# A change to a kernel

A Trainium2 kernel in raw Bass. Each change is traced through the code before it is run; then its result is given, and at the end why.

## The inputs

From the reference program:

~~~python
D_MODEL = 1024
BATCH = 1
SEQ = 256
DEPTH = 2
CHUNK = 64
MEM_LEN = 256
Q_BLOCK = 128
RMS_EPS = 1e-6
NEG_INF = -1e30
FOX_HEAD_DIM = 64
FOX_HEADS = (D_MODEL // 2) // FOX_HEAD_DIM
DIFF_QK_DIM = 64
DIFF_V_DIM = 2 * DIFF_QK_DIM
DIFF_HEADS = (D_MODEL // 2) // DIFF_V_DIM
ATTN_IN_WIDTH = 3 * FOX_HEADS * FOX_HEAD_DIM + FOX_HEADS + DIFF_HEADS * (4 * DIFF_QK_DIM + DIFF_V_DIM)
MLSTM_HEADS = 4
MLSTM_V_DIM = D_MODEL // MLSTM_HEADS
MLSTM_QK_DIM = MLSTM_V_DIM // 2
MLSTM_CONV = 4
MLSTM_IN_WIDTH = 2 * MLSTM_HEADS * MLSTM_QK_DIM + 2 * MLSTM_HEADS * MLSTM_V_DIM + 2 * MLSTM_HEADS
XATTN_HEADS = 4
XATTN_HEAD_DIM = D_MODEL // XATTN_HEADS
D_FF = 256 * math.ceil(8 * D_MODEL / 3 / 256)
FFN_CONV = 3
N_EVEN = (DEPTH + 1) // 2
N_ODD = DEPTH // 2
GRID_W = 64
CTX_LEN = 256
ROPE_BASE = 10000.0
EPS = 1e-6
MLA_HEADS = 8
MLA_NOPE = 64
MLA_ROPE = 32
MLA_QK = MLA_NOPE + MLA_ROPE
MLA_V = 64
MLA_Q_RANK = 384
MLA_KV_RANK = 256
GQA_HEADS = 8
GQA_KV_HEADS = 2
def setup_inputs(seed=0):
    out = dict(first_inputs(seed))
    for name, value in second_inputs(seed + 1).items():
        if name != "x":
            out[name + "_2"] = value
    return out
def setup_inputs(seed=0):
    import zlib
    import numpy as np
    out = dict(_drawn_inputs(seed))
    spreads = {}
    factors = {'mix_norm': 2.738,
     'xattn_norm': 8.0,
     'mem_norm': 8.0,
     'ffn_norm': 3.289,
     'diff_lk1': 8.0,
     'diff_lq2': 8.0,
     'diff_subln': 5.982,
     'mlstm_b_i': 64.0,
     'mlstm_head_norm': 8.0,
     'ffn_conv_b': 3.367,
     'final_norm': 2.994,
     'ctx_2': 3.317,
     'b_mod_2': 4.074,
     'g_norm1_2': 8.0,
     'g_norm2_2': 6.572,
     'g_cq_2': 8.0,
     'g_ckv_2': 8.0,
     'g_qn_mla_2': 8.0,
     'g_kn_mla_2': 8.0,
     'g_qn_gqa_2': 8.0,
     'g_kn_gqa_2': 8.0,
     'conv_b_2': 8.0}
    for name, (base, spread) in spreads.items():
        noise = np.random.default_rng([zlib.crc32(name.encode()), seed]).standard_normal(out[name].shape)
        drawn = base * np.exp(spread * noise) if base else spread * noise
        out[name] = __import__('jax').numpy.asarray(drawn.astype(out[name].dtype))
    for name, factor in factors.items():
        out[name] = (out[name] * factor).astype(out[name].dtype)
    return out
~~~

## The kernel

This version passes the check below. Parts that the changes do not touch are left out, as marked.

~~~python
from contextlib import ExitStack
import numpy as np
import concourse.bass as bass
from concourse import mybir
F32 = mybir.dt.float32
ALU = mybir.AluOpType
ACT = mybir.ActivationFunctionType
AX_X = mybir.AxisListType.X
P = 128
D = 1024
DK = D // P
T = 256
# ... lines 13 to 26 left out
def cut(tiles, size=4 * DK):
    return [tiles[i:i + size] for i in range(0, len(tiles), size)]
def weight_stages():
    st = []
    kv0, kv1 = "xattn_wkv0", "xattn_wkv1"
    st.append(("memkv0", cut(down_tiles(kv0, DK, range(8)) + wide_tiles(kv0, DK, D)
                             + wide_tiles(kv0, DK, D + 512))))
# ... lines 34 to 36 left out
    st.append(("memv0", [wide_tiles(kv1, DK, D)]))
# ... lines 38 to 47 left out
    st.append(("memv1", [wide_tiles(kv1, DK, D + 512)]))
# ... lines 49 to 53 left out
    for l in range(2):
# ... lines 55 to 66 left out
        for t in range(4):
            for b, name in enumerate((f"w_br_mla_2{l}", f"w_br_gqa_2{l}", f"w_four_2{l}")):
                g0, g1 = [down_tiles(w, DK, [2 * t + i], col=1952 + b * D) for i in range(2)]
# ... lines 70 to 75 left out
def ffn_stages(s, up, down):
    tiles = []
    for m in range(FM):
        g, u = down_tiles(up, DK, [m]), down_tiles(up, DK, [m], col=FF)
        tiles += g[0::2] + g[1::2] + u[0::2] + u[1::2]
    return [(f"up{s}", cut(tiles)), (f"down{s}", cut(down_tiles(down, FM, range(8)), 2 * FM))]
MOD_TILES = 6 * DK
def slab_table():
    table, at = [], 0
    for stage, slabs in weight_stages():
        for tiles in slabs:
            assert len(tiles) <= SLOT_TILES
            table.append((stage, tiles, at))
            at += len(tiles) * P * P
    return table, at
def small_columns():
# ... lines 92 to 104 left out
    sizes["subln"] = 1
# ... lines 106 to 130 left out
    at, out = 0, {}
    for n, c in sizes.items():
        out[n] = (at, c)
        at += c
    return out, at
EPS_OF = {"plain": 0, "subln": 1, "q_mla": 2, "q_gqa": 3, "one": 4}
# ... lines 137 to 139 left out
EPS_VALUE = {"plain": EPS, "subln": EPS * SUBLN_SCALE, "q_mla": EPS * MLA_QK, "q_gqa": EPS * GQA, "one": 1.0}
class Counts:
# ... lines 142 to 144 left out
    def tick(self, sem, *label):
        self.value[sem] = self.value.get(sem, 0) + 1
        assert label not in self.found, label
# ... lines 148 to 156 left out
    def of(self, *label, turn=0, back=0):
        if self.known is None:
            return self.handles["tensor_done"], 1
        sem, value, per_turn = self.known[label]
        return self.handles[sem], value + (turn - back) * per_turn if per_turn else value
    def loop(self, eng, start, turns):
        return Loop(self, eng, start, turns)
class Loop:
# ... lines 165 to 167 left out
        self.before = dict(self.c.value)
# ... lines 169 to 171 left out
    def __exit__(self, *a):
        self.fori.__exit__(*a)
        c = self.c
        per = {s: v - self.before.get(s, 0) for s, v in c.value.items()}
# ... lines 176 to 181 left out
def two_blocks(nc, x_in, mem_in, ctx_in, c_in, small_in, weights_in, mod_in, out, known):
    table, _ = slab_table()
    cols, n_small = small_columns()
    first_slab = {}
    for g, (stage, _, _) in enumerate(table):
        first_slab.setdefault(stage, g)
    with ExitStack() as ctx:
        def sb(name, shape):
# ... lines 190 to 196 stand in the diff
        tick, of = C.tick, C.of
        TD, SD, VD, GD = "tensor_done", "scalar_done", "vector_done", "gpsimd_done"
# ... lines 199 to 204 left out
        arena = sb("arena", [P, ARENA])
# ... lines 206 to 219 left out
        def area(at, *shape):
            n = int(np.prod(shape))
            v = arena[:, at:at + n]
            names = " ".join("abc"[:len(shape)])
            return v.rearrange(f"p ({names}) -> p {names}", **{"abc"[i]: shape[i] for i in range(1, len(shape))}) \
                if len(shape) > 1 else v
        MEM = SQ[:, :, T:2 * T]
        MEMN = [area(10240, DK, T), XN[:, :, T:2 * T]]
        KM = [area(0, DK, T), X[:, :, T:2 * T]]
        VM = [area(2048, DK, T), SQ[:, :, T:2 * T]]
        Q1 = area(4096, DK, T)
        K1 = area(6144, DK, T)
        V1 = area(8192, 2, 1024)
        O1 = area(10240, DK, T)
        OG = area(12288, DK, T)
# ... lines 235 to 241 stand in the diff
        QN = area(0, 4, 512)
        QR = area(2048, 2, 512)
        KN = area(3072, 4, 512)
        KR = area(5120, 2, 512)
        KRAW = area(6144, 512)
        spare = [area(6656, 3, 512), area(17920, 3, 512)]
# ... lines 248 to 252 left out
        VA = area(8192, 4, 512)
        QG = area(10240, 4, 512)
        KG = area(12288, 512)
        VG = area(12800, 4, P)
        FR = area(13312, 4, 512)
        OM = area(15360, 4, 512)
        OQ = area(17408, 4, 512)
        OF = SQ[:, 0:4, :]
        CQ = area(15360, 3, 512)
        CKV = area(16896, 2, 512)
        AB = spare[0][:, 0:2, :].rearrange("p r (l e) -> p r l e", l=2)
        Y = area(0, 8, 512)
# ... lines 265 to 268 left out
        def col(name, i=0, lo=0, hi=P):
            a, n = cols[name]
            assert i < n
# ... lines 272 to 283 left out
        def lend(bank, *labels):
            lent[bank] = list(labels)
        class Stream:
            slab, tile = 0, 0
        def next_tiles(pe, n=1):
            g, t = Stream.slab, Stream.tile
            if g == 0 and t == 0:
                pe.wait_ge(sems["landed_first"], 16)
            elif g == 0 and t == DK:
                pe.wait_ge(sems["landed_second"], 16)
            elif t == 0 or (g == 0 and t == 2 * DK):
                pe.wait_ge(sems[f"landed{g % 2}"], 16 * (g // 2 + 1))
            assert t + n <= len(table[g][1])
            Stream.tile += n
            return slots[g % 2][:, t * P:(t + n) * P]
        def used(mm):
            if Stream.tile == len(table[Stream.slab][1]):
# ... lines 301 to 310 left out
        def tensor_norm(pe, s, units, first=0, end=None):
            for u, un in list(enumerate(units))[first:end]:
# ... lines 313 to 317 left out
                n = sum(len(chunks_of(j)) for j in pieces)
# ... lines 319 to 345 left out
        def scalar_norm(act, s, units, after=()):
# ... lines 347 to 375 left out
        def vector_norm(dve, s, units, outs=True):
            for u, un in enumerate(units):
# ... lines 378 to 381 left out
                inv = un.get("spare", PTR[0:un["parts"], u % 2, 0:un["n"]])
# ... lines 383 to 405 left out
        def norm_x(s, src, dst, gain, ready, segs, shift=None, scale=1.0, span=None):
# ... lines 407 to 414 left out
            return [dict(pieces=pieces, parts=P, ones=ones, n=n, scale=1.0 / D, eps="plain", outs=outs,
                         ready=ready, ring=2)]
        def tensor_linear(pe, s, jobs, j0=0):
            for j, job in enumerate(jobs, j0):
                claim(pe, job["bank"])
                last = len(job["groups"]) - 1
                for i, (o, terms) in enumerate(job["groups"]):
                    for k, (lhs, rhs, label) in enumerate(terms):
                        if label is not None and j == 0 and i == 0:
                            pe.wait_ge(*of(*label))
                        for need in job.get("needs", {}).get((i, k), []):
# ... lines 426 to 440 left out
                        if i == last and k == len(terms) - 1:
                            if streams:
                                finish(mm, s, "job", j)
                            else:
                                mm.then_inc(*tick(TD, s, "job", j))
                        elif streams:
                            used(mm)
                    if i == 0 and "between" in job:
                        job["between"](pe)
                lend(job["bank"], *[(s, "read", j, r) for r in range(len(job["reads"]))])
                if "then" in job:
                    job["then"](pe)
        def reads_linear(eng, sem, which, s, jobs, j0=0):
            for j, job in enumerate(jobs, j0):
                waited = False
                for r, (w, op) in enumerate(job["reads"]):
                    if w != which:
                        continue
                    if not waited:
                        eng.wait_ge(*of(s, "job", j))
                        for label in job.get("after", []):
# ... lines 462 to 465 left out
        def conv_spec(block, segs):
            n = T * len(segs)
            taps = [(1, -1), (0, -2)] if block == "a" else [(0, -1), (2, 1)]
# ... lines 469 to 488 stand in the diff
                    vector_mod_product(dve, w, c[:, g, :, :], MOD[:, 0, n, g:g + 1], w if g else MODP)\
# ... lines 490 to 495 stand in the diff
        def vector_mod_end(dve, l, n, last):
            for label in last:
# ... lines 498 to 512 left out
        for q in range(MOD_TILES):
            LATE[3 + q // 4 if q < 16 else 7 + (q - 16) // 7 if q < 30 else 9 + (q - 30) // 6].append(q)
        def vector_late_tile(dve, q):
            w = late_slots[q % 2]
            dve.wait_ge(sems[f"late_landed{q % 2}"], 16 * (q // 2 + 1))
# ... lines 518 to 531 left out
        P1C, U2, U3, CU = area(13312, T), area(13568, T), area(13824, T), area(14080, 2 * T)
# ... lines 533 to 564 left out
        def tensor_up_seven(pe, s, norm, segs):
# ... lines 566 to 569 left out
            assert Stream.slab == g0 and Stream.tile == 0
            def first(i):
                slot, landed = w_slab(s, i, None)
                pe.wait_ge(sems[f"landed{slot}"], landed)
# ... lines 574 to 587 left out
            def body(i, turn, m):
# ... lines 589 to 596 left out
                if not odd:
                    pe.wait_ge(sems[f"landed{slot}"], landed)
# ... lines 599 to 743 left out
        def gpsimd_up_seven(pool, s, n, early=None):
            def weight_sums(i, turn):
# ... lines 746 to 750 left out
                if not odd or (turn is None and i == 0):
                    pool.wait_ge(sems[f"landed{slot}"], landed)
# ... lines 753 to 772 left out
        D_S1 = [area(14592 + KH * P * i, KH * P) for i in range(2)]
# ... lines 774 to 777 left out
        def d_token_sums(n):
# ... lines 779 to 782 left out
            return [[(0, KH, XN_TILES[:, 0:KH, :])], [(0, KH, area(11264, KH, T))],
                    [(0, 8, area(17408, 8, T)), (8, KH, PR_TILES[:, 0:3, :])],
                    [(0, 5, PR_TILES[:, 3:8, :]), (5, 10, XN_TILES[:, KH:16, :]), (10, KH, area(14080, 1, T))]]
# ... lines 786 to 789 left out
        def d_slab(s, p):
            g = first_slab[f"down{s}"] + p
            return slots[g % 2], sems[f"landed{g % 2}"], 16 * (g // 2 + 1)
# ... lines 793 to 803 left out
        def tensor_down_seven(pe, s, pairs, n, then=None):
# ... lines 805 to 808 left out
            for p in range(pairs):
                assert Stream.slab == first_slab[f"down{s}"] + p and Stream.tile == 0
# ... lines 811 to 840 left out
                lend(d_bank(p, "p4"), (d, "read", 2 * p + 1, 0))
                pe.wait_ge(*of(d, "s4", p))
                product("p3", a12, lambda k: b[1][1][:, k, :]).then_inc(*tick(TD, "slab", Stream.slab))
# ... lines 844 to 850 stand in the diff
            _, (b21, b22) = d_hidden(n)
            t1, t2, t3, t4 = d_token_sums(n)
            u2, u3, c22 = D_U2[:, 0:h], D_U3[:, 0:h], D_C22[:, 0:h]
# ... lines 854 to 863 left out
            for p in range(pairs):
# ... lines 865 to 914 left out
                dve.wait_ge(*of(d, "c21", p))
                add_to_x(p, 1, 0, ps["p4"]).then_inc(*tick(VD, d, "read", 2 * p + 1, 0))
# ... lines 917 to 923 stand in the diff
            slot, landed, value = d_slab(s, p)
            a11, _, a21, a22 = d_quarters(slot)
# ... lines 926 to 940 left out
        def tensor_attention(pe, s, units, ready=(), midway=None):
            for label in ready:
                pe.wait_ge(*of(*label))
            def scores(u):
# ... lines 945 to 947 left out
                for label in un.get("ready", []):
# ... lines 949 to 967 left out
            def values(u):
                un = units[u]
                bank = OBANK + un["out"] % 2
                if un["out_first"]:
                    claim(pe, bank)
                pe.wait_ge(*of(s, "probs_t", u))
                for r0, r1, c0, c1, v, t0, a, z in un["values"]:
                    mm = pe.matmul(PS[r0:r1, bank, c0:c1], v, PTR[:, u % 2, t0:t0 + c1 - c0],
                                   start=a, stop=z, skip_group_check=True)
                mm.then_inc(*tick(TD, s, "values", u))
                if un["out_last"]:
                    lend(bank, (s, "out", un["out"]))
            for u in range(len(units) + LAG + 1):
# ... lines 981 to 986 left out
                if u > LAG:
                    values(u - LAG - 1)
        def scalar_attention(act, s, units, midway=None):
# ... lines 990 to 1008 left out
            def output(u):
                un = units[u]
                if un["out_last"]:
                    act.wait_ge(*of(s, "values", u))
# ... lines 1013 to 1021 left out
        def vector_attention(dve, s, units):
# ... lines 1023 to 1074 left out
            def copy_t(u):
                un = units[u]
                dve.wait_ge(*of(s, "turned", u))
                if u >= 2:
                    dve.wait_ge(*of(s, "values", u - 2))
# ... lines 1080 to 1097 left out
        def tensor_pairs(pe, s, units, ready, early=None, late=None):
# ... lines 1099 to 1118 left out
            def values(u):
                un = units[u]
                bank = 6 + un["out"] % 2
                if un["out_first"]:
                    claim(pe, bank)
                for i in range(2):
                    pe.wait_ge(*of(s, "probs_t", u, i))
                for i, r0, r1, c0, c1, v, t0, a, z in un["values"]:
                    mm = pe.matmul(PS[r0:r1, bank, c0:c1], v, PT[u % 2][:, i, t0:t0 + c1 - c0], start=a, stop=z,
                                   skip_group_check=True)
                mm.then_inc(*tick(TD, s, "values", u))
                if un["out_last"]:
                    lend(bank, (s, "out", un["out"]))
            for u in range(len(units) + 4):
# ... lines 1133 to 1136 left out
                if u >= 4:
                    values(u - 4)
# ... lines 1139 to 1142 left out
        def scalar_pairs(act, s, units, early=()):
# ... lines 1144 to 1159 left out
            def output(u):
                un = units[u]
                if un["out_last"]:
                    act.wait_ge(*of(s, "values", u))
                    act.activation(un["dst"], PS[:, 6 + un["out"] % 2, 0:T], ACT.Copy)\
                        .then_inc(*tick(SD, s, "out", un["out"]))
            def copy_t(u):
                act.wait_ge(*of(s, "turned", u, 1))
                if u >= 2:
                    act.wait_ge(*of(s, "values", u - 2))
# ... lines 1170 to 1180 left out
        def vector_pairs(dve, s, units):
# ... lines 1182 to 1223 left out
            def copy_t(u):
                dve.wait_ge(*of(s, "turned", u, 0))
                if u >= 2:
                    dve.wait_ge(*of(s, "values", u - 2))
# ... lines 1228 to 1293 left out
        def add(**parts):
            for e, f in parts.items():
                prog[e].append(f)
        def add_norm(s, units, after=()):
# ... lines 1298 to 1321 left out
            job["then"] = lambda pe: tensor_norm(pe, s, units)
# ... lines 1323 to 1373 left out
        def add_out_halves(s, rhs, ready, k_tiles, last, gate, norms, x_at, part=seg, seven=None):
# ... lines 1375 to 1378 left out
            def tensor(pe):
                if seven:
                    tensor_down_seven(pe, *seven)
                if not seven:
                    w = next_tiles(pe, first * k_tiles)
                    for k0 in (0, k_tiles - 4):
                        for m in range(first):
# ... lines 1386 to 1396 left out
                            if m == first - 1:
                                finish(mm, s, "job", m)
                            else:
                                mm.then_inc(*tick(TD, s, "job", m))
# ... lines 1401 to 1425 left out
            def vector(dve):
                if seven:
                    vector_down_seven(dve, *seven, gate)
                for m in range(0 if seven else first):
                    dve.wait_ge(*of(s, "job", m))
# ... lines 1431 to 1463 left out
        def half_norms(s, gain, before, shift=None):
            return [[f"{s}{g}", norm_x(f"{s}{g}", X, XN, gain, after_out_half(before, g), [0], shift=shift, span=(g * P, P))]
                    for g in range(2)]
        def tensor_first_halves(pe, s, ready):
            w = next_tiles(pe, 4 * DK)
            for g in range(2):
                for m in range(4):
# ... lines 1471 to 1480 left out
                    if g and m == 1:
                        mm.then_inc(*tick(TD, s, "job", 0))
                    elif g and m == 3:
                        finish(mm, s, "job", 1)
# ... lines 1485 to 1492 left out
        def attention_unit(kind, scores, rows_, blocks, values, out_, first, last, dst, src, **more):
            return dict(kind=kind, scores=scores, rows=rows_, blocks=blocks, values=values, out=out_,
# ... lines 1495 to 1502 left out
        def fox_units():
            units = []
            for t in range(4):
# ... lines 1506 to 1517 left out
                units.append(dict(scores=sc, rows=tri_rows("mask_causal"), blocks=TRI_BLOCKS, values=vals, out=t,
                                  out_first=True, out_last=True, dst=O1[:, t, :]))
            for h in range(4):
# ... lines 1521 to 1526 left out
                units.append(dict(scores=sc, rows=tri_rows("mask_chunk"), blocks=TRI_BLOCKS, values=vals, out=4 + h,
# ... lines 1528 to 1565 left out
        def first_columns(eng):
            eng.wait_ge(sems["loaded_small"], 16)
        def vector_start(dve):
            dve.wait_ge(sems["loaded_rest"], 16)
            dve.memset(tiny[:, 63:64], 0.0).then_inc(sems[CD], PAIRS)
# ... lines 1571 to 1580 left out
        def tensor_start(pe):
            pe.wait_ge(sems["loaded_rest"], 16)
# ... lines 1583 to 1586 left out
        def scalar_start(act):
            act.wait_ge(sems["loaded_rest"], 16)
            act.wait_ge(*of("lambda", "sums"))
            act.activation(tiny[:, 2:4], PS[:, 5, 0:2], ACT.Exp).then_inc(*tick(SD, "lambda", "exps"))
        add(scalar=first_columns, vector=first_columns, tensor=first_columns)
        x_ready = [[] for _ in range(4)]
        prev_ready = x_ready
        for l in range(2):
            mixnorm = norm_x(f"mixnorm{l}", X, XN, lambda m, g, l=l: col(f"mix_norm{l}", m), prev_ready, [0])
            if l == 0:
# ... lines 1597 to 1599 left out
                un = dict(pieces=pieces, parts=P, ones=ones, n=T, scale=1.0 / D, eps="plain", ring=2,
# ... lines 1601 to 1603 left out
                MEMG, MEMR = area(12288, DK, T), area(14336, T)
                def vector_mem_gain(dve):
                    for m in range(0, DK, 2):
                        dve.wait_ge(sems[f"loaded_mem{m // 2}"], 16)
# ... lines 1608 to 1610 left out
                def scalar_mem_gain(act):
                    for m in range(1, DK, 2):
                        act.wait_ge(sems[f"loaded_mem{m // 2}"], 16)
# ... lines 1614 to 1624 left out
                jobs[0]["then"] = lambda pe, un=un: tensor_norm(pe, "memnorm", [un])
                jobs[2]["then"] = lambda pe, mixnorm=mixnorm: tensor_norm(pe, "mixnorm0", mixnorm)
                add(tensor=lambda pe, jobs=jobs: tensor_linear(pe, "memkv0", jobs))
# ... lines 1628 to 1631 left out
                add(vector=lambda d, jobs=jobs: reads_linear(d, VD, "vector", "memkv0", jobs[:3]))
                add(scalar=lambda a: a.wait_ge(sems["loaded_x"], 16))
                add(scalar=lambda a, mixnorm=mixnorm: scalar_norm(a, "mixnorm0", mixnorm,
                                                                     [("memnorm", "rstd", 0)]),
                    vector=lambda d, mixnorm=mixnorm: vector_norm(d, "mixnorm0", mixnorm),
                    gpsimd=lambda p, mixnorm=mixnorm: gpsimd_norm(p, "mixnorm0", mixnorm))
                add(vector=lambda d, jobs=jobs: reads_linear(d, VD, "vector", "memkv0", jobs[3:], 3))
# ... lines 1639 to 1645 stand in the diff
            ready = at_out(s, DK)
            xn = lambda k: XN[:, k, 0:T]
            if l == 0:
# ... lines 1649 to 1664 left out
                    if kind == 0:
                        return [("scalar", act_op(Q1[:, t:t + 2, :], src, scale=-0.125))]
                    return [("vector", copy_op(K1[:, t:t + 2, :], src))]
# ... lines 1668 to 1676 stand in the diff
                           [V1[:, t, h * 512:(h + 1) * 512] for h in range(2) for t in range(2)])
                add_pairs("fox", fox_units(), [("fox", "F"), ("lambda", "ready"), ("foxin", "read", 5, 0),
                                               ("foxin", "read", 7, 0), ("foxin", "tokread", 3)])
                un = [dict(pieces=[(O1[:, 4 + h, :], SQ[:, h, 0:T], [SQ[:, h, 0:T]])], parts=P, ones=ones, n=T,
                           scale=SUBLN_SCALE / P, eps="subln", ring=4, spare=OG[:, h, :], ready=[[("fox", "out", 4 + h)]],
                           outs=[(O1[:, 4 + h, :], O1[:, 4 + h, :], col("subln"), None, slice(0, T))])
                      for h in range(4)]
                def tensor_subln(pe, un=un):
                    tensor_norm(pe, "subln", un, 0, 3)
                    tensor_memory_values(pe, 0, between=lambda pe: tensor_norm(pe, "subln", un, 3))
# ... lines 1687 to 1696 stand in the diff
                    claim(pe, 4)
                    for k in range(DK):
# ... lines 1699 to 1833 left out
            s = f"xnorm{l}"
            q_jobs = feature_jobs(xn, at_out(s, DK), 8, lambda j, bank: [
                ("scalar", act_op(Q1[:, 2 * j:2 * j + 2, :], copies(None, bank), scale=-0.0625))])
# ... lines 1837 to 1843 stand in the diff
                    tensor_first_halves(pe, "xq1", lambda k, g: (f"xnorm1{g}", "out", 0, k))
                    tensor_linear(pe, "xq1", q_jobs[2:], 2)
                add(tensor=tensor_xq, scalar=lambda a, q_jobs=q_jobs: reads_linear(a, SD, "scalar", "xq1", q_jobs))
            add_attention(f"xatt{l}", cross_units(l), [(f"xq{l}", "read", 3, 0)] + (
                [("memkv0", "read", 3, 1), ("memkv0", "tokread", 3)] if l == 0 else
# ... lines 1849 to 1856 stand in the diff
                f_halves = half_norms("fnorm1", lambda m, g: col("ffn_norm1", m), "xo1")
                add_out_halves("xo1", lambda k, c: O1[:, k, c], lambda k: [("xatt1", "out", k // 2)], DK, range(4, DK),
                               None, f_halves, (0, DK - 1), TOKEN_HALVES)
            ctx_norm = norm_x("bnorm_ctx", X, XN, lambda m, g: GAIN[:, 0, 0, m, g:g + 1], [[] for _ in range(4)], [1],
                              shift=lambda m, g: MOD[:, 0, m, g:g + 1])
            add_ffn(f"a{l}", "a", [0], lambda m, g, l=l: [("fnorm0" if l == 0 else f"fnorm1{g}", "out", 0, m)], aside=(
                "bnorm_ctx", ctx_norm, lambda a: (a.wait_ge(*of("modgain", 0, 0)), a.wait_ge(sems["loaded_ctx"], 16)))
# ... lines 1864 to 1869 left out
        for l in range(2):
# ... lines 1871 to 1873 left out
            if l == 0:
                add(scalar=lambda a: (a.wait_ge(*of("modgain", 0, 1)), a.wait_ge(sems["loaded_ctx"], 16)))
# ... lines 1876 to 1893 left out
            def tensor_kv(pe, s=s, jobs=jobs, order=order, norm_of=norm_of, inside=l == 0):
                w = next_tiles(pe, 4 * DK)
                for g in order:
                    for j in range(4):
# ... lines 1898 to 1909 left out
                        elif j < 3:
                            mm.then_inc(*tick(TD, s, "job", j))
                        else:
                            finish(mm, s, "job", j)
# ... lines 1914 to 1945 left out
            else:
                jobs = []
                for j in range(6):
                    tiles = [[0, 1], [2], [3, 4], [5, 6], [7, 8], [9, 10]][j]
                    bank = j % 4
                    groups = [(PS[:, bank, i * T:(i + 1) * T], [(P, xq(k), None) for k in range(DK)])
                              for i in range(len(tiles))]
                    t0, n = tiles[0], len(tiles)
# ... lines 1954 to 1976 left out
            def vector_sin(dve, name, tmp, sn, bank, before=None, ro=ro):
                if before:
                    dve.wait_ge(*of(ro, "done", before))
                dve.wait_ge(*of(ro, "rot", name))
                dve.tensor_tensor(tmp, PS[:, bank, 0:T], sn, ALU.mult).then_inc(*tick(VD, ro, "sin", name))
            def gpsimd_done(pool, name, ap, tmp, ro=ro):
                pool.wait_ge(*of(ro, "sin", name))
                pool.wait_ge(*of(ro, "cos", name))
                pool.tensor_tensor(ap[:, 0:T], ap[:, 0:T], tmp, ALU.add).then_inc(*tick(GD, ro, "done", name))
            kr_tmp = KR[:, 0, 0:T]
            jobs[1]["then"] = lambda pe, l=l, rot=tensor_rot, m=rope_m: rot(pe, "KRAW", KRAW, m[0], 5,
# ... lines 1988 to 1994 left out
            add(gpsimd=lambda p, cos=gpsimd_cos, done=gpsimd_done, m=rope_m, t=kr_tmp: (cos(p, "KRAW", KRAW, m[1]),
                                                                                        done(p, "KRAW", KRAW, t)),
# ... lines 1997 to 2099 left out
            tiles = {("KG", 0): (3, KG, KG, 512, 2, 0, kg, rope_g)}
            for t in range(4):
                tiles["QG", t] = (2, QG[:, t, 0:nq], None, nq, 2, t, None, rope_g)
# ... lines 2103 to 2143 left out
            def vector_out(dve, name, t, hn=hn, ro=ro, tiles=tiles, bank_of=bank_of):
                g, dst, src, n, _, _, gain, _ = tiles[name, t]
                if name == "KR" and t == 0:
                    dve.wait_ge(*of(ro, "done", "KRAW"))
                dve.wait_ge(*of(hn, "spread", name, t))
                dve.scalar_tensor_tensor(out=dst, in0=src, scalar=gain, in1=PS[:, bank_of["S", name, t], 0:n],
                                         op0=ALU.mult, op1=ALU.mult).then_inc(*tick(VD, hn, "out", name, t))
# ... lines 2151 to 2253 left out
            for fam in range(2):
                for t in range(4):
# ... lines 2256 to 2263 left out
                    for g in segs:
# ... lines 2265 to 2274 left out
                        else:
# ... lines 2276 to 2279 left out
                            units.append(dict(scores=sc, rows=[(c0, c1, None) for c0, c1 in FULL], blocks=FULL_BLOCKS,
                                              rstd=QRST[:, 2:4, fam, 2 * t:2 * t + 2],
                                              values=vals, out=n_out, out_first=True, out_last=True, dst=dst))
                        n_out += 1
            pair_ready = [(ro, "done", ropes[-1]), (hn, "out", *tasks[-1][1:]), (f"low{l}", "tokread", 3),
# ... lines 2285 to 2294 left out
            TM = area(4096, 16 * T).rearrange("p (s k t) -> p s k t", s=4, t=T)
            BA, BD, BB, BC, BE, BBR = 0, 1, 2, 3, 4, 5
            def merge_slot(u, g_merge=g_merge):
                g = g_merge + u
                return slots[g % 2], sems[f"landed{g % 2}"], 16 * (g // 2 + 1)
# ... lines 2300 to 2315 left out
            def tensor_merge(pe, s=s, l=l, nq=nq, hq=hq, n_out=n_out, fu=fu, gate=gate_whole, slot_of=merge_slot,
                             quarters=merge_quarters, sums=merge_sums, g_merge=g_merge, TM=TM):
                assert Stream.slab == g_merge and Stream.tile == 0
# ... lines 2319 to 2373 left out
            def scalar_merge(act, s=s, l=l, nq=nq, hq=hq, n_units=len(units)):
                act.wait_ge(*of(f"batt{l}", "turned", n_units - 1, 0))
                def sigmoid(j, src):
                    if j >= 4:
                        act.wait_ge(*of(s, "sum" if steps[j // 2 - 2][1] else "gated", j - 4))
# ... lines 2379 to 2382 left out
                for u in range(1, len(steps)):
                    if l == 0 and u == 2:
                        act.wait_ge(sems["loaded_c"], 16 * 3)
# ... lines 2386 to 2394 left out
            def vector_merge(dve, s=s, l=l, nq=nq, hq=hq, fu=fu, n_units=len(units), slot_of=merge_slot,
# ... lines 2396 to 2450 left out
                if l == 0:
                    for n in range(2):
                        vector_mod_end(dve, 1, n, [("late", MOD_TILES - 1)])
            def gpsimd_merge(pool, s=s, nq=nq, slot_of=merge_slot, quarters=merge_quarters, sums=merge_sums):
                for u, (t, b) in enumerate(steps):
# ... lines 2456 to 2461 left out
                    if b:
                        for i in range(2):
                            j, m = 2 * u + i, 2 * t + i
                            pool.wait_ge(*of(s, "gated", j))
                            if b == 2:
                                pool.wait_ge(*of(s, "sum", j - 2))
                            op = pool.tensor_tensor(Y[:, m, 0:nq], Y[:, m, 0:nq], GT[:, j % 4, 0:nq], ALU.add)
                            op.then_inc(*tick(GD, s, "sum", j))
                            if b == 2:
                                C.found[(s, "merged", m)] = C.found[(s, "sum", j)]
# ... lines 2472 to 2515 left out
        def _(sp):
            first = cols["first"][0]
            sp.dma_start(small[:, 0:first], small_in[:, 0:first]).then_inc(sems["loaded_small"], 16)
            def load_mem(i):
                src = mem_in.rearrange("p (k t) -> p k t", t=T)
                sp.dma_start(MEM[:, 2 * i:2 * i + 2, :], src[:, 2 * i:2 * i + 2, :]).then_inc(sems[f"loaded_mem{i}"], 16)
            load_mem(0)
            def load(g, n_tiles, src):
# ... lines 2524 to 2534 stand in the diff
                n = len(table[g][1]) * P * P
                return weights_in[table[g][2]:table[g][2] + n].rearrange("(p c) -> p c", p=P)
# ... lines 2537 to 2540 left out
            def static_slab(g):
                stage = table[g][0]
# ... lines 2543 to 2547 left out
            while g < len(table):
                stage = table[g][0]
                if g == 1:
                    sp.dma_start(X[:, :, 0:T], x_in.rearrange("p (k t) -> p k t", t=T))\
                        .then_inc(sems["loaded_x"], 16)
                if g == 2:
                    sp.dma_start(small[:, first:], small_in[:, first:]).then_inc(sems["loaded_rest"], 16)
                s = stage[2:]
                if stage == "upa1" and g == first_slab[stage] + 2:
                    sp.wait_ge(*of("slab", first_slab[stage] - 1))
                    sp.dma_start(X[:, :, T:2 * T], ctx_in.rearrange("p (k t) -> p k t", t=T))\
                        .then_inc(sems["loaded_ctx"], 16)
                if stage.startswith("up") and g == first_slab[stage] + 3:
                    g0 = first_slab[stage] + 1
                    n = len(table[g0][1]) * P * P
                    src = weights_in[table[g0][2]:table[g0][2] + 2 * W_TURNS * n]\
                        .rearrange("(s p c) -> s p c", p=P, c=n // P)
                    with C.loop(sp, 1, W_TURNS - 1) as turn:
                        for j in range(2):
                            sp.wait_ge(*slot_free(g0 + j, turn, g0))
# ... lines 2568 to 2570 left out
                if g >= 2:
                    sp.wait_ge(*slot_free(g))
                if g == 0:
                    for i, sem in enumerate(("landed_first", "landed_second")):
                        half = slice(i * DK * P, (i + 1) * DK * P)
                        sp.dma_start(slots[0][:, half], piece(0)[:, half]).then_inc(sems[sem], 16)
                        for m in range(1, DK // 2) if i == 0 else ():
                            load_mem(m)
                    sp.dma_start(slots[0][:, 2 * DK * P:4 * DK * P], piece(0)[:, 2 * DK * P:4 * DK * P])\
                        .then_inc(sems["landed0"], 16)
                else:
                    load(g, len(table[g][1]), piece(g))
                if g == 2:
                    load_c(0)
# ... lines 2585 to 2592 stand in the diff
                    for q in range(2):
                        load_late(q)
                if 4 <= v <= 12:
                    for q in range(len(LATE[v - 1]) and LATE[v - 1][0] + 2, min(LATE[v - 1][-1] + 3, MOD_TILES)):
                        sp.wait_ge(*of("late", q - 2))
                        load_late(q)
                g += 1
            for j in range(DK // 2):
                for i in range(2):
                    for g in range(2):
                        sp.wait_ge(*of("db1", "read", 2 * j + i, g))
                sp.dma_start(out.rearrange("p (k t) -> p k t", t=T)[:, 2 * j:2 * j + 2, :], X[:, 2 * j:2 * j + 2, 0:T])\
                    .then_inc(sems["stored"], 16)
            sp.wait_ge(sems["stored"], 16 * (DK // 2))
        assert Stream.slab == len(table)
# ... lines 2608 to 2624 left out
    add(vector=vector_part, scalar=scalar_part)
# ... lines 2626 to 2630 left out
def weight_arrays(inp):
# ... lines 2632 to 2638 left out
    for l in range(2):
        a = inp["w_in_2"][l].copy()
        a[:, 928:1440] = a[:, 928:1440].reshape(D, 2, 4, 64).transpose(0, 2, 1, 3).reshape(D, 512)
        w[f"w_in_2{l}"] = a
        w[f"w_br_gqa_2{l}"] = inp["w_br_gqa_2"][l].reshape(2, 4, 64, D).transpose(1, 0, 2, 3).reshape(512, D)
# ... lines 2644 to 2651 left out
def weight_stream(inp):
    w = weight_arrays(inp)
    table, size = slab_table()
    out = np.zeros(size, np.float32)
    for _, tiles, at in table:
        n = len(tiles)
        slab = out[at:at + n * P * P].reshape(P, n, P)
        for i, (name, r, c, nr, ncol) in enumerate(tiles):
            slab[:nr, i, :ncol] = w[name][r:r + nr, c:c + ncol]
    return out
def mod_stream(inp):
    w = inp["w_mod_2"].transpose(0, 2, 1).reshape(-1, P, D)
    return np.ascontiguousarray(w)
def rows_of_c(inp):
    c = np.concatenate([inp["c_2"][0], inp["c_ctx_2"]])
    return np.ascontiguousarray(np.broadcast_to(c, (P, 2 * D)))
# ... lines 2668 to 2681 left out
def small_array(inp):
    cols, n = small_columns()
    out = np.zeros((P, n), np.float32)
    def put(name, a):
        at, c = cols[name]
        a = np.asarray(a)
        assert a.shape[1] == c, (name, a.shape, c)
        out[:a.shape[0], at:at + c] = a
# ... lines 2690 to 2699 left out
    put("subln", inp["diff_subln"][0][:, None])
# ... lines 2701 to 2746 left out
    put("rot_mla", sum(rotation(32 * q, 32) for q in range(4)))
# ... lines 2748 to 2762 left out
def kernel(**inputs):
# ... lines 2764 to 2767 left out
    for _ in range(2):
        nc = bacc.Bacc("TRN2", target_bir_lowering=False, num_devices=1)
        args = [nc.dram_tensor(n, shape, F32, kind="ExternalInput").ap() for n, shape in
                (("in_x", [P, DK * T]), ("in_mem", [P, DK * T]), ("in_ctx", [P, DK * T]),
                 ("in_c", [P, 2 * D]), ("in_small", [P, n_small]), ("in_weights", [stream]),
                 ("in_mod", [2 * MOD_TILES, P, D]))]
# ... lines 2774 to 2777 left out
    return np.ascontiguousarray(y.reshape(P, DK, T).transpose(2, 1, 0)).reshape(1, T, D)
~~~

## The check

Each version is built for the chip and then run in the instruction-level simulator with its race detector on. The run must end, and the outputs must be finite and agree with the reference within bounds. A version can fail by a data race, a semaphore race, a deadlock, NaN or inf, wrong values, a read of memory that it has not written, or a refusal by the build. The simulator fills memory that was never written with NaN and refuses most reads of bytes that still belong to an earlier tile.

## Change 1, to the kernel above

~~~diff
--- before.py
+++ after.py
@@ -190,7 +190,7 @@
             return ctx.enter_context(nc.sbuf_tensor(name, shape, F32))
         sems = {}
         for n in ("tensor_done", "scalar_done", "vector_done", "gpsimd_done",
-                  "landed0", "landed1", "mod_landed0", "mod_landed1", "late_landed0", "late_landed1", "loaded_c", "landed_first", "landed_second", "loaded_x", "loaded_mem0", "loaded_mem1", "loaded_mem2", "loaded_mem3", "loaded_ctx", "loaded_small", "loaded_rest",
+                  "landed0", "landed1", "mod_landed0", "mod_landed1", "mod_landed2", "late_landed0", "late_landed1", "loaded_c", "landed_first", "landed_second", "loaded_x", "loaded_mem0", "loaded_mem1", "loaded_mem2", "loaded_mem3", "loaded_ctx", "loaded_small", "loaded_rest",
                   "conv_done", "stored"):
             sems[n] = ctx.enter_context(nc.semaphore(n))
         C = Counts(known, sems)
@@ -235,7 +235,7 @@
         H = area(0, FM, 512)
         HB = area(FM * 512, 4, 512).rearrange("p (r h) t -> p r h t", r=2)
         MODC = [X[:, :, T:2 * T].rearrange("p (g j) t -> p g j t", g=2), area(12288, 2, 4, T)]
-        mod_slots = [area(16384 + D * i, 4, T) for i in range(2)]
+        mod_slots = [[area(at, 4, T) for at in (16384, 17408, third)] for third in (12288, 14592)]
         MODP = area(18432, 4, T)
         LATEC, LATEP = area(8192, 2, D), area(12288, D)
         late_slots = [area(10240 + D * i, D) for i in range(2)]
@@ -469,20 +469,16 @@
             centre = 2 if block == "a" else 1
             return n, taps, centre
         MOD_HALF = MOD_TILES // 2
-        MOD_LOADS = {g: [] for g in range(len(table))}
-        for g, n in zip((3, 4, 5, 6, 7, 8, 9, 10, 12, 13, 14, 15, 16, 17, 18), (4, 3, 3, 3, 3, 3, 3, 2, 4, 4, 2, 3, 4, 6, 1)):
-            done = sum(len(v) for v in MOD_LOADS.values())
-            MOD_LOADS[g] = list(range(done, done + n))
-        assert sum(len(v) for v in MOD_LOADS.values()) == MOD_TILES
+        MOD_SLOTS, MOD_OUT, MOD_XO = 3, 35, 40
         def vector_mod_product(dve, w, c, total, scratch):
             return dve.tensor_tensor_reduce(scratch, w, c, 1.0, 0.0, ALU.mult, ALU.add, total)
         def vector_mod_tiles(dve, *tiles):
             for n in tiles:
-                w = mod_slots[n % 2]
-                c = MODC[n // MOD_HALF]
-                if n % MOD_HALF == 0:
-                    dve.wait_ge(*of("silu_c", n // MOD_HALF))
-                dve.wait_ge(sems[f"mod_landed{n % 2}"], 16 * (n // 2 + 1))
+                w = mod_slots[n >= MOD_OUT][n % MOD_SLOTS]
+                c = MODC[n >= MOD_XO]
+                if n in (0, MOD_XO):
+                    dve.wait_ge(*of("silu_c", int(n >= MOD_XO)))
+                dve.wait_ge(sems[f"mod_landed{n % MOD_SLOTS}"], 16 * (n // MOD_SLOTS + 1))
                 for g in range(2):
                     if g == 0 and n:
                         dve.wait_ge(*of("mod_tile", n - 1, 0))
@@ -490,6 +486,14 @@
                         .then_inc(*tick(VD, "mod_tile", n, g))
                 if n % MOD_HALF == MOD_HALF - 1:
                     vector_mod_end(dve, 0, n // MOD_HALF, [("mod_tile", n, 1)])
+        def gpsimd_mod_loads(pool, tiles):
+            for n in tiles:
+                if n == MOD_OUT:
+                    pool.wait_ge(*of("subln", "out", 3, 0))
+                if n >= MOD_SLOTS:
+                    pool.wait_ge(*of("mod_tile", n - MOD_SLOTS, 1))
+                pool.dma_start(mod_slots[n >= MOD_OUT][n % MOD_SLOTS], mod_in[n].rearrange("p (j t) -> p j t", t=T))\
+                    .then_inc(sems[f"mod_landed{n % MOD_SLOTS}"], 16)
         def scalar_silu_c(act, f):
             act.wait_ge(sems["loaded_c"], 16 * (f + 1))
             act.activation(MODC[f], MODC[f], ACT.Silu).then_inc(*tick(SD, "silu_c", f))
@@ -844,7 +848,7 @@
                 C.found[(d, "p3", p)] = C.found[("slab", Stream.slab)]
                 lend(d_bank(p, "p3"), (d, "read", 2 * p, 1))
                 Stream.slab += 1
-                if then and p == 0:
+                if then and p == 1:
                     then(pe)
         def vector_down_seven(dve, s, pairs, n, gate, then=None):
             h, d = n // 2, f"d{s}"
@@ -917,7 +921,7 @@
                 dve.wait_ge(*of(d, "p3", p))
                 dve.wait_ge(*of(d, "x12", p))
                 add_to_x(p, 0, 1, ps["p3"]).then_inc(*tick(VD, d, "read", 2 * p, 1))
-                if then and p == 0:
+                if then and p == 1:
                     then(dve)
         def gpsimd_down_sums(pool, s, p):
             d = f"d{s}"
@@ -1639,7 +1643,8 @@
                 add_tokens("memkv0", lambda k, t: MEMN[0][:, k, t * P:(t + 1) * P], 2, DK, 2, 0,
                            [VM[0][:, 4 * t + 2 * h:4 * t + 2 * h + 2, :] for h in range(2) for t in range(2)])
                 add(scalar=scalar_start, vector=vector_start, tensor=tensor_start)
-                add(scalar=lambda a: scalar_silu_c(a, 0), vector=lambda d: vector_mod_tiles(d, *range(0, 7)))
+                add(scalar=lambda a: scalar_silu_c(a, 0), vector=lambda d: vector_mod_tiles(d, *range(0, 8)),
+                    gpsimd=lambda p: gpsimd_mod_loads(p, range(0, MOD_OUT)))
             else:
                 add_norm_within("mixnorm1", mixnorm, "memk2", memory_keys(2))
             s = f"mixnorm{l}"
@@ -1668,9 +1673,9 @@
                 fox_jobs = feature_jobs(xn, lambda k: None, 16, fox_reads)
                 def vector_foxin(dve, jobs=fox_jobs):
                     for j, job in enumerate(jobs):
-                        vector_mod_tiles(dve, *{2: range(7, 12), 3: (12,), 6: range(13, 18)}.get(j, ()))
+                        vector_mod_tiles(dve, *{2: range(8, 16), 6: range(16, 23)}.get(j, ()))
                         reads_linear(dve, VD, "vector", "foxin", [job], j)
-                    vector_mod_tiles(dve, *range(18, MOD_HALF))
+                    vector_mod_tiles(dve, *range(23, 33))
                 add(tensor=lambda pe, jobs=fox_jobs: tensor_linear(pe, "foxin", jobs),
                     scalar=lambda a, jobs=fox_jobs: reads_linear(a, SD, "scalar", "foxin", jobs), vector=vector_foxin)
                 add_tokens("foxin", lambda k, t: XN[:, k, t * P:(t + 1) * P], 2, DK, 2, 0,
@@ -1687,10 +1692,10 @@
                 add(tensor=tensor_subln, scalar=lambda a, un=un: scalar_norm(a, "subln", un),
                     vector=lambda d, un=un: vector_norm(d, "subln", un))
                 add(scalar=lambda a: scalar_memory_values(a, 0))
-                add(scalar=lambda a: scalar_silu_c(a, 1))
+                add(scalar=lambda a: scalar_silu_c(a, 1), gpsimd=lambda p: gpsimd_mod_loads(p, range(MOD_OUT, 43)))
                 add_out("mixout0", lambda k: O1[:, k, :],
                         lambda k: ("fox", "out", 3) if k < 4 else ("subln", "out", k - 4, 0), DK, [0],
-                        [(24, 25), (26, 27), (28, 29), ()])
+                        [(33, 34), (35, 36, 37), (38, 39), ()])
             else:
                 lw = sm("lstm_w").rearrange("p (k h) -> p k h", k=DK)
                 def tensor_lstm_gates(pe, lw=lw):
@@ -1837,7 +1842,6 @@
             if l == 0:
                 units = norm_x(s, X, XN, lambda m, g: col("xattn_norm0", m), after_out("mixout0", [0], None), [0])
                 add_norm_within(s, units, "memk0", memory_keys(0))
-                add(vector=lambda d: vector_mod_tiles(d, *range(30, 40)))
                 add_linear("xq0", q_jobs)
             else:
                 def tensor_xq(pe, q_jobs=q_jobs):
@@ -1849,8 +1853,9 @@
                 [("memk3", "read", 0, 0), ("memv0", "tokread", 1), ("memv1", "tokread", 1)]))
             s = f"fnorm{l}"
             if l == 0:
+                add(gpsimd=lambda p: gpsimd_mod_loads(p, range(43, MOD_TILES)))
                 add_out("xo0", lambda k: O1[:, k, :], lambda k: ("xatt0", "out", k // 2), DK, [0],
-                        [(40, 41), (42, 43), (44, 45), (46, 47)])
+                        [(40, 41, 42), (43, 44, 45), (46, 47), ()])
                 units = norm_x(s, X, XN, lambda m, g: col("ffn_norm0", m), after_out("xo0", [0], None), [0])
                 add_norm_within(s, units, "memk1", memory_keys(1))
             else:
@@ -2524,11 +2529,6 @@
                 sp.dma_start(slots[g % 2][:, 0:n_tiles * P], src).then_inc(sems[f"landed{g % 2}"], 16)
             def load_c(f):
                 sp.dma_start(MODC[f], c_in.rearrange("p (g j t) -> p g j t", g=2, t=T)).then_inc(sems["loaded_c"], 16)
-            def load_mod(n):
-                if n >= 2:
-                    sp.wait_ge(*of("mod_tile", n - 2, 1))
-                sp.dma_start(mod_slots[n % 2], mod_in[n].rearrange("p (j t) -> p j t", t=T))\
-                    .then_inc(sems[f"mod_landed{n % 2}"], 16)
             def load_late(q):
                 sp.dma_start(late_slots[q % 2], mod_in[MOD_TILES + q]).then_inc(sems[f"late_landed{q % 2}"], 16)
             def piece(g):
@@ -2585,8 +2585,6 @@
                 if g == first_slab["mixout0"] + 1:
                     sp.wait_ge(*of("subln", "out", 3, 0))
                     load_c(1)
-                for n in MOD_LOADS[g]:
-                    load_mod(n)
                 v = g - first_slab["merge0"]
                 if v == 2:
                     sp.dma_start(LATEC, c_in.rearrange("p (g k) -> p g k", g=2)).then_inc(sems["loaded_c"], 16)
~~~

### Trace

**1. The hunks in order.**
- a. A new semaphore, `mod_landed2`.
- b. `mod_slots` becomes two lists of three areas of 1024 words: 16384, 17408, and a third at 12288 or 14592.
- c. `MOD_LOADS` goes. `vector_mod_tiles` takes slot `[n >= 35][n % 3]`, reads `MODC[n >= 40]`, and waits on `mod_landed{n % 3}`.
- d. New `gpsimd_mod_loads` issues the tile DMAs from Pool.
- e, f. `then` in the tensor and vector down passes moves from `p == 0` to `p == 1`.
- g. Vector takes tiles 0..7; Pool loads 0..34.
- h. `vector_foxin` takes 8..15, 16..22, 23..32.
- i. Pool loads 35..42 after `subln`; `mixout0` takes 33..39.
- j. Tiles 30..39 before `xq0` are removed.
- k. Pool loads 43..47; `xo0` takes 40..47.
- l, m. `load_mod` and its calls leave the SP queue.

**2. Counts and coverage.** `MOD_TILES` = 48 and `MOD_HALF` = 24. Loads cover 0..34, 35..42, 43..47. Reads cover 0..7, 8..15, 16..22, 23..32, 33..39, 40..47, in rising order. Tile 0 waits for `mod_landed0` ≥ 16, tile 2 for `mod_landed2` ≥ 16, tile 23 for `mod_landed2` ≥ 128, tile 47 for `mod_landed2` ≥ 256. Load n is issued only after `("mod_tile", n - 3, 1)`, so each semaphore has one DMA in flight. The Trainium skill, "DMA: Bandwidth & Descriptors", asks for one semaphore per in-flight slot, and the code has that. No semaphore race here.

**3. Legality.** A float32 to float32 copy from `mod_in[n]`, shape [128, 4, 256], into SBUF from the Pool queue, with an increment of 16. Pool may issue DMAs and no PSUM operand is involved. No tensor grows.

**4. The third slot at 12288.** It spans arena words 12288..13311 and serves tiles 2, 5, ..., 32. Who else owns those words? `MEMG = area(12288, DK, T)` spans 12288..14335, `OG` spans the same words, and `MODC[1]` too. Slot 12288 therefore covers `MEMG[:, 0:4, :]` and `OG[:, 0:4, :]`.

**5. First trips of the Pool loads.** For n = 0, 1, 2, `n == MOD_OUT` is false and `n >= MOD_SLOTS` is false, so the function itself issues three DMAs with no wait. The only order comes from what stands earlier in the Pool program. The printed earlier entry is `gpsimd_norm(p, "mixnorm0", mixnorm)`, whose body is left out. Does load 2 come after the last use of `MEMG`?
- `MEMG` is written by `vector_mem_gain` and `scalar_mem_gain`; its readers are left out. The `MEMR` beside it and the split of `reads_linear` into `jobs[:3]` and `jobs[3:]` place its use in the `memkv0` jobs, while `add_tokens("memkv0", ...)` reads `MEMN[0]` at 10240..12287, outside the slot.
- `jobs[2]["then"]` runs `tensor_norm(pe, "mixnorm0", ...)` after job 2 on the tensor engine. `vector_norm(d, "mixnorm0")` stands after the vector reads of `jobs[:3]`, and `scalar_norm` takes `("memnorm", "rstd", 0)` as `after`.
- A Pool wait on any `mixnorm0` tick produced after that statistic therefore covers jobs 0..2. Whether job 3 reads `MEMG`, and what `gpsimd_norm` waits on, is not printed.

The printed lines neither close nor prove this race. It stays the open point.

**6. Slots 16384 and 17408, first loads.** The removed `load_mod` ran behind `sp.wait_ge(*slot_free(3))`; that wait goes with it. Printed users of 16384..18431 are `CQ`, `CKV`, `OM`, `OQ`, `spare[1]`, `H`, `HB` and the down sums, all in the feed-forward or second block. None runs before tile 0, so nothing printed conflicts.

**7. Slot 12288 against `OG` in `subln`.** `spare=OG[:, h, :]`, h = 0..3, is exactly 12288..13311, and `vector_norm` picks it up as `inv = un.get("spare", ...)`. The last load there is tile 32, since 33 and 34 use slots 0 and 1. Vector waits for that DMA and reads tile 32 at the end of `vector_foxin`, before all of `vector_pairs`. `subln` unit h waits on `("fox", "out", 4 + h)`, which follows `values`, which waits on `probs_t` from the vector `copy_t`. That tick comes many vector instructions and waits after tile 32. The range end of 33 fits this boundary exactly.

**8. `MODC[1]`.** `load_c(1)` writes 12288..14335 after `sp.wait_ge(*of("subln", "out", 3, 0))`, later than tile 32. It is first read at tile 40 behind `("silu_c", 1)`. Tiles 24..39 now read `MODC[0]` = `X[:, :, T:2T]`, holding the same `c_in` under Silu, so values agree. That region is also `KM[1]`. Its writers are `memory_keys(...)`, bodies left out; the first printed one, `memk0`, is added after `mixout0`, where tile 39 is read. `MOD_XO` = 40 switches source just before that. The norm inside `memk0` depends on `after_out("mixout0", ...)`, and the last group `()` leaves no tile for the final vector job.

**9. The third slot at 14592.** Words 14592..15615, tiles 35, 38, 41, 44, 47. It clears `MODC[1]` (ends 14335) and `MEMR` (14336..14591). Load 35 waits on `("subln", "out", 3, 0)` and on tile 32. The fox temporaries are left out, but they precede `subln`. `D_S1` at 14592 and `H` come after tile 47, which is read inside `xo0`, ahead of `fnorm0`. Temporaries of `xatt0` near these words are not printed; loads 41 (prefetched) sit there during it.

**10. Deadlock.** Pool blocks in the first loop until tile 31 is read, inside `vector_foxin`. Vector needs `silu_c 0`, the landings and the `foxin` jobs there; no printed Pool work lies between. Tiles 33, 34 are already landed for `mixout0`. The second loop's last load, 42, waits on tile 39, read in `mixout0`; a Pool share of `xnorm0` follows it without a cycle. Loads 43..47 wait on tiles 40..44, read in `xo0` groups that need only `xatt0` and earlier loads: 43 waits on 40, 47 on 44. Pool's `fnorm0` work comes after. No cycle shows.

**11. `then` at `p == 1`.** Both engines move together, so claims and lends keep a matching order. Eight output tiles give four pairs, so p = 1 exists. The hook is the `bnorm_ctx` aside, which needs `("modgain", 0, 0)` from tile 23 and `loaded_ctx`; a later position only relaxes those. Its outputs go to `XN[:, :, T:2T]`. The new position keeps those bytes untouched for one pair longer.

**12. Weighing.** No fault is certain from the printed lines. Counts, indices and boundaries 33, 35 and 40 match the reuse of 12288 and of `X[:, :, T:2T]`. The riskiest new access is the Pool DMA of tile 2 into 12288 over `MEMG`; it is ordered only by `gpsimd_norm(p, "mixnorm0", mixnorm)` standing ahead of it in the Pool program, which trails job 2 of `memkv0`. If a later job reads `MEMG`, a data race would be met first. The forecast is a pass, with that race as the main alternative.

Verdict before the run: it passes the check (chance of passing: 57 in 100).

### Result

The version failed with a data race.

~~~text
RaceCondition: Single-core race (core 0)
WRITE(arena) without proper synchronization with prior op READ(arena) which is PE instruction #47, but this WRITE is only synchronized with PE instructions through #22. The current op is SDMA packets on SWDGE queue 0 (qPoolDynamic) engines 0,1,2,3,4,5,6,7,8,9,10,11,12,13,14,15 (#2 on engine 0).
Prior Instruction I-114 :  PE Matmult out=[dt.float32@PS_set+1280:[[4096, 128], [1, 256]]] in=[dt.float32@arena_set+12288:[[19456, 128], [1, 256]], dt.float32@slot1_set+1024:[[5632, 128], [1, 128]]] start_tensor_calc=True stop_tensor_calc=False tile_size=(128, 128) tile_position=(0, 0) 
Current Instruction I-16440 :  PL DMACopy out=[dt.float32@arena_set+12288:[[19456, 128], [1, 1024]]] in=[dt.float32@in_mod_set+262144:[[1024, 128], [1, 1024]]] queue=qPoolDynamic mode=Copy oob_is_err=True cce_op=AluOpType.bypass single_packet=False ant_dge_precooked=False  update:S[mod_landed2]+=16
~~~

## Trying a fix

Step 5's open point is the fault: I-16440, tile 2's load, overwrites `MEMG` at 12288 while PE #47, likely job 2 of `memkv0`, is unordered; Pool's order ends at #22. Waiting for `memkv0` `tokread` 3 before load 0 covers every job and restores the removed delay for both other slots.

~~~diff
--- before.py
+++ after.py
@@ -489,4 +489,6 @@
         def gpsimd_mod_loads(pool, tiles):
             for n in tiles:
+                if n == 0:
+                    pool.wait_ge(*of("memkv0", "tokread", 3))
                 if n == MOD_OUT:
                     pool.wait_ge(*of("subln", "out", 3, 0))
~~~

The last token read follows the last token product, and the tensor engine reaches that only after every `memkv0` job, so all its `MEMG` reads precede load 0. Vector meets tile 0 after those token reads in program order, so no cycle shows. The remaining risk is a hidden conflict: left-out temporaries at 12288 or 14592, or an early `memk0` write into `MODC[0]`. Chance of passing: 66 in 100.

The patched version passed the check.

The pass confirms that waiting for the token reads orders the loads after the reported reader; it was not run on a chip. It cures the fault but adds more order than needed: loads 0 and 1, which no message named, now wait too, and load 2 waits also for the token products, whose printed call reads `MEMN[0]` and not `MEMG`. "Vector meets tile 0 after those token reads in program order" guesses at the left-out `add_tokens`, and wrongly: the token reads are on the scalar engine. A narrower wait shows in the printed labels: `("memkv0", "job", 3)` before load 2 alone, if job 3 is the last reader of `MEMG`.

## Why change 1 failed

A write must be ordered after every earlier read of those bytes; the message gives the rule. Before the change no mod slot lay over `MEMG[:, 0:4, :]`, and `load_c(1)` wrote there only behind `subln`.

A chip could be harmed, depending on timing (not run). The Trainium skill, "DMA: Bandwidth & Descriptors", states that DMA engines wait on no semaphore, so modulation weights could replace `MEMG` while matmuls read it.

The trace in hindsight. Step 5 found the pair and left it open on a condition: "A Pool wait on any `mixnorm0` tick produced after that statistic therefore covers jobs 0..2." It also said that the waits of `gpsimd_norm` are not printed. The quoted sentence is itself false if "that statistic" is `("memnorm", "rstd", 0)`, the last one named: `jobs[0]["then"]` issues its matmuls straight after job 0, so a scalar `mixnorm0` tick behind it need not follow jobs 1 and 2.

Step 12, "which trails job 2 of `memkv0`", took the order for a fact. The message contradicts it if #47 belongs to job 2, and its addresses say so: the output is the second half of bank 2, and the weights at word 1024 of slot 1 are tile 8 after the 32 tiles of slab 0. With eight tiles to an output tile that is the start of output tile 5, the second of job 2. The lines that build the jobs are left out.

The printed order was enough to doubt job 3. `jobs[2]["then"]` puts the `mixnorm0` matmuls before job 3, and `vector_norm` for `mixnorm0` stands before the reads of `jobs[3:]`. No printed `mixnorm0` path therefore reaches job 3, whose weights, the rest of the 64 `down_tiles`, likely meet the same `MEMG`.

Step 6 noted the lost `slot_free(3)` wait, which likely meant that slab 1 was consumed, but tested it only against 16384 and 17408. It also listed `H` and `HB` wrongly as users of 16384..18431: with `FM` = 2816 / 128 = 22 (its definition is left out), `H` spans 0..11263 and `HB` spans 11264..13311. This slip did not bear on the failure. The patched version's pass shows no second fault left under its wait. Since that wait also holds back loads 0 and 1, the pass does not show that they need none.

To carry over. When loads move to another queue, or a slot comes to alias a live buffer, check the first load into each slot, which has no ring wait. Name the wait, direct or through a chain of waits, that puts the issue of the load after every earlier read and write of those bytes. If the whole code holds no such wait and no explicit drain or barrier in between, treat the load as unordered with an engine's earlier compute reads and writes of those bytes, such as these matmuls; where lines are left out, it stays open.
